# A change to a kernel

A Trainium2 kernel in raw Bass. Each change is traced through the code before it is run; then its result is given, and at the end why.

## The inputs

From the reference program:

~~~python
D_MODEL = 1024
BATCH = 1
SEQ = 512
DEPTH = 2
N_MIXERS = 2
N_A_LAYERS = (DEPTH + 1) // 2
N_B_LAYERS = DEPTH // 2
EPS = 1e-6
HG_HEADS = 6
HG_KDIM = 128
HG_VDIM = 128
HG_CHUNK = 64
HG_F = HG_HEADS * HG_KDIM
HG_V = HG_HEADS * HG_VDIM
MLA_HEADS = 6
MLA_Q_LORA = 384
MLA_KV_LORA = 256
MLA_NOPE = 128
MLA_ROPE = 64
MLA_QK = MLA_NOPE + MLA_ROPE
MLA_VDIM = 128
ROPE_THETA = 10000.0
Q_BLOCK = 128
MEM_LEN = 256
MEM_HEADS = 4
MEM_HDIM = 64
MEM_W = MEM_HEADS * MEM_HDIM
MIX_W = 768
OUT_W = MIX_W + MEM_W
HG_IN_W = 2 * HG_F + 2 * HG_V + MEM_W
MLA_IN_W = MLA_Q_LORA + MLA_KV_LORA + MLA_ROPE + MEM_W
D_FF = 2816
CONV_W = 3
DEPTH_2 = 1
CTX_LEN = 256
GRID_W = 64
W_CONV = 512
W_FNO = 512
N_FGROUPS = 4
N_HEADS = 8
HEAD_DIM = 64
W_ATTN = N_HEADS * HEAD_DIM
WIN_H = 8
WIN_W = 16
Q_BLOCK_W = 16
K_BLOCK_W = 2 * WIN_W
N_BRANCH = 3
NEG_INF = -1e30
D_IN = 4 * W_CONV + 2 * W_FNO + 4 * W_ATTN + N_BRANCH * D_MODEL
KV_LO = 4 * W_CONV + 2 * W_FNO + W_ATTN
def setup_inputs(seed=0):
    out = dict(first_inputs(seed))
    for name, value in second_inputs(seed + 1).items():
        if name != "x":
            out[name + "_2"] = value
    return out
def setup_inputs(seed=0):
    import zlib
    import numpy as np
    out = dict(_drawn_inputs(seed))
    spreads = {}
    factors = {'mix_norm_g': 3.416,
     'ffn_norm_g': 2.847,
     'mem_norm_g': 8.0,
     'mem_q_norm_g': 8.0,
     'mem_k_norm_g': 8.0,
     'conv_b': 2.941,
     'hg_lb_logits': 2.729,
     'hg_out_norm_g': 4.768,
     'mla_qa_norm_g': 8.0,
     'mla_kva_norm_g': 8.0,
     'mla_q_norm_g': 8.0,
     'mla_k_norm_g': 8.0,
     'ctx_2': 8.0,
     'c_ctx_2': 3.944,
     'norm_g_2': 5.454,
     'b_ada_2': 8.0,
     'b_in_2': 8.0,
     'b_conv_2': 64.0,
     'rpb_2': 200.0,
     'w_br_c_2': 2.769}
    for name, (base, spread) in spreads.items():
        noise = np.random.default_rng([zlib.crc32(name.encode()), seed]).standard_normal(out[name].shape)
        drawn = base * np.exp(spread * noise) if base else spread * noise
        out[name] = __import__('jax').numpy.asarray(drawn.astype(out[name].dtype))
    for name, factor in factors.items():
        out[name] = (out[name] * factor).astype(out[name].dtype)
    return out
~~~

## The kernel

This version passes the check below. Parts that the changes do not touch are left out, as marked.

~~~python
from contextlib import ExitStack
import numpy as np
import concourse.bass as bass
from concourse import mybir
from concourse.alu_op_type import AluOpType as ALU
F32, F32R, U32, I32 = mybir.dt.float32, mybir.dt.float32r, mybir.dt.uint32, mybir.dt.int32
ACT = mybir.ActivationFunctionType
AX = mybir.AxisListType.X
P, T, D, KC = 128, 512, 1024, 8
NMEM = 256
FF = 2816
FC = FF // P
HH = 6
# ... lines 14 to 17 left out
KCS = [0, 8, 24, 32]
S_Z0 = 0
S_M = S_Z0 + 6
S_Z0B = S_M + 4
S_O0 = S_Z0B + 7
# ... lines 23 to 25 left out
S_UQ = S_Z1 + 4
S_O1 = S_UQ + 6
# ... lines 28 to 35 left out
S_F = S_BA + 2
# ... lines 37 to 65 left out
        self.eng, self.sem, self.n = eng, sem, 0
# ... lines 67 to 70 left out
def build(nc, dr, out):
# ... lines 72 to 74 left out
    def at(name, off, shape, dt=F32):
# ... lines 76 to 92 left out
    tb = [scr[:, 2, :], scr[:, 3, :]]
    rstd4 = scr[:, 0, :]
    def w(name, kb, shape, dt=F32):
        return at(name, WORK + int(kb * KB), shape, dt)
# ... lines 97 to 102 left out
    memT = w("memT", 60, [P, KC, NMEM])
    msq = w("msq", 68, [P, 3, NMEM])
    mtok = w("mtok", 76, [P, 2, D])
    sqx, rstd2 = w("sqx", 76, [P, T]), w("rstd2", 78, [P, T])
    hq, hk, hb, hgate = (w(n, k, [P, HH, T]) for n, k in (("hq", 0), ("hk", 12), ("hb", 24), ("hgate", 36)))
    hv = w("hv", 48, [P, 4, HH * P])
    hA = w("hA", 60, [P, HH, T])
    qm0 = w("qm0", 72, [P, 2, T])
    km0 = w("km0", 84, [P, 2, NMEM])
    vm0 = w("vm0", 86, [P, 2, NMEM])
    hkT = hk[:].rearrange("p h (c k) -> p h c k", k=P)
    hS = w("hS", 24, [P, 3, HH, P])
# ... lines 115 to 121 stand in the diff
    lh, ll = w("lh", 52, [P, 5, T], F32R), w("ll", 62, [P, 5, T], F32R)
    cosT, sinT = w("cosT", 72, [P, T]), w("sinT", 74, [P, T])
    mv = at("mv", HR, [P, 4, HH * P])
    prm = [at("prm0", HR + 12 * KB, [P, 2, T]), w("prm1", 12, [P, 2, T])]
# ... lines 126 to 130 left out
    oh1, ol1 = w("oh1", 16, [P, HH, T], F32R), w("ol1", 34, [P, HH, T], F32R)
# ... lines 132 to 162 left out
    ps = nc.alloc_psum_tensor("ps", [P, 8, T], F32)
    def cc(name, a=0, n=None):
        return con[:, COFF[name] + a:COFF[name] + a + (n or dict(CON)[name])]
    def vv(name, j=0, n=1):
        return vec[:, VOFF[name] + j:VOFF[name] + j + n]
    nmx, sm, rc = small[:, 0:4], small[:, 4:8], small[:, 8:12]
# ... lines 169 to 176 left out
    with ExitStack() as ctx:
        def sem(name):
            return ctx.enter_context(nc.semaphore(name))
        raw_ready = [sem("raw_ready0"), sem("raw_ready1")]
        hi_ready, lo_ready = sem("hi_ready"), sem("lo_ready")
        used = sem("used")
        emptied = sem("emptied")
        x_in = [sem(f"x_in{i}") for i in range(4)]
        v_in, c_in, k_in, m_in = (sem(n) for n in ("v_in", "c_in", "k_in", "m_in"))
        tr, ev = sem("tr"), sem("ev")
        sq_ready, sq_added, sum_ready, rstd_ready = sem("sq_ready"), sem("sq_added"), sem("sum_ready"), sem("rstd_ready")
        msq_ready, msq_added = sem("msq_ready"), sem("msq_added")
        nx_hi, nx_lo, f_sc = sem("nx_hi"), sem("nx_lo"), sem("f_sc")
        t_ready, thi_ready, split_done = sem("t_ready"), sem("thi_ready"), sem("split_done")
        yn_ready, hn_sq, hn_mm, hn_rstd, hn_done = (sem(n) for n in ("yn_ready", "hn_sq", "hn_mm", "hn_rstd", "hn_done"))
        ch_act, ch_dve = sem("ch_act"), sem("ch_dve")
# ... lines 193 to 205 stand in the diff
        pos_in, rp_d, rp_a, rot_mm, rot_rd = (sem(n) for n in ("pos_in", "rp_d", "rp_a", "rot_mm", "rot_rd"))
        nl_hi, nl_lo, krs, tok_mm, v_ev = (sem(n) for n in ("nl_hi", "nl_lo", "krs", "tok_mm", "v_ev"))
        tok_ready = sem("tok_ready")
        m_mm, m_ev, m_sq, m_rs, m_gain, m_rp = (sem(n) for n in ("m_mm", "m_ev", "m_sq", "m_rs", "m_gain", "m_rp"))
        g_sc, g_mx, g_ex, g_pn, g_tp, g_pt, g_pv = (sem(n) for n in ("g_sc", "g_mx", "g_ex", "g_pn", "g_tp", "g_pt", "g_pv"))
        q_act = sem("q_act")
        ctx_in, b_in, dft_in = sem("ctx_in"), sem("b_in"), sem("dft_in")
        vt_c, vt_tr, vt_ev = sem("vt_c"), sem("vt_tr"), sem("vt_ev")
        df_mm, df_ev, df_w = sem("df_mm"), sem("df_ev"), sem("df_w")
        half_used, half_taken = sem("half_used"), sem("half_taken")
# ... lines 216 to 233 stand in the diff
        def spread(x, h):
            return x.to_broadcast([P, 3 * T // (2 * h), h])
        def rst(r):
            return rstd if r % 2 == 0 else rstd2[:]
        def sqbuf(i):
            return sqacc if i % 2 == 0 else sqx[:]
# ... lines 240 to 246 left out
        def place(pr, k):
            return FLAT.index((pr, k))
        def taken(pr, k):
            return sum(j not in (5, 6, 8) for _, j in FLAT[:place(pr, k) + 1])
        def finished(pr, k):
# ... lines 252 to 260 stand in the diff
        def _(sp):
            def load_x(q):
                sp.dma_start(xtok[:, :, 256 * q:256 * q + 256],
                             dr["x"].rearrange("a (t p) d -> p (a t) d", p=P)[:, :, 256 * q:256 * q + 256]).then_inc(x_in[q], 16)
            def load(s, src):
                if s >= 2:
                    sp.wait_ge(lo_ready, s - 1)
                wd = src.shape[1]
                sp.dma_start(wraw[:, s % 2, 0:wd], src).then_inc(raw_ready[s % 2], 16)
            def load_many(s0, n, dram):
# ... lines 271 to 275 left out
                with sp.Fori(0, (n - i0) // 2) as i:
                    for u in range(2):
                        s = s0 + i0 + u
                        src = dram[bass.ds(2 * i + (i0 + u), 1), :, :].rearrange("a p n -> (a p) n")
                        sp.wait_ge(lo_ready, 2 * i + (s - 1))
                        sp.dma_start(wraw[:, s % 2, 0:wd], src).then_inc(raw_ready[s % 2], 16)
# ... lines 282 to 287 left out
            with sp.Fori(0, (S_O0 - 3) // 2) as i:
                for u in range(2):
                    src = dr["w0"][bass.ds(2 * i + (2 + u), 1), :, :].rearrange("a p n -> (a p) n")
# ... lines 291 to 307 left out
        def _(pe):
            mm = nc.tensor.matmul
            def three(o, wsl, asl, K, moving_w=False):
                for k in range(K):
                    for n, (a, b) in enumerate(((0, 0), (0, 1), (1, 0))):
                        l, r = (wsl(a, k), asl(b, k)) if not moving_w else (asl(b, k), wsl(a, k))
                        last = mm(o, l, r, start=(k == 0 and n == 0), stop=(k == K - 1 and n == 2))
                return last
            def wv(par, cols, width=256, off=0, n=P):
                return lambda a, k: (whi, wlo)[a][:, par, k * cols + off:k * cols + off + n]
            def hv_(k0=0):
                return lambda a, k: (hh, hl)[a][:, k0 + k, :]
            def first_slot(S, q, ready=split_done, act=None, order=range(8)):
                x = act or hv_()
                pe.wait_ge(lo_ready, S + 1)
                for j, k in enumerate(order):
                    pe.wait_ge(ready, q + j + 1)
                    for b in range(2):
                        o, w_ = ps[:, 2 * (S % 2) + b, :], wv(S % 2, 256, off=b * P)
# ... lines 327 to 369 left out
            def plain(par, act=None, K=8):
                a = act or hv_()
                for b in range(2):
                    last = three(ps[:, 2 * par + b, :], wv(par, 256, off=b * P), a, K)
                return last
# ... lines 375 to 390 left out
                    last = nc.tensor.transpose(ps[:, 4 + n % 2, tt * P:(tt + 1) * P], xtok[:, tt, n * P:(n + 1) * P], cc("ident"))
                last.then_inc(tr, 1)
            def norm_sum(n):
# ... lines 394 to 396 left out
                mm(ps[:, 7, :], cc("ones"), tb[1], start=False, stop=True).then_inc(sum_ready, 1)
            def out_slots(S, q, early=False, act=None, order=range(8)):
                x = act or hv_()
                def body(par):
                    return plain(par, x)
                pe.wait_ge(emptied, S - 1 if early else S)
                first_slot(S, q, act=x, order=order)
                slot_loop(S + 1, 2, body, early=early)
                s = S + 3
                pe.wait_ge(emptied, s - 1)
                pe.wait_ge(lo_ready, s + 1)
# ... lines 408 to 413 stand in the diff
                pe.wait_ge(lo_ready, s + 1)
                plain(s % 2).then_inc(used, 1)
            first_slot(S_Z0, 0, nx_lo)
            norm_sum(0)
            pe.wait_ge(m_in, 16)
            for n in range(4):
                pe.wait_ge(ev, 8 + n - 1)
                for j in range(4):
                    k, mt = 2 * n + j // 2, j % 2
                    last = nc.tensor.transpose(ps[:, 4 + n % 2, j * P:(j + 1) * P], mtok[:, mt, k * P:(k + 1) * P], cc("ident"))
# ... lines 424 to 429 left out
            mm(ps[:, 4, 0:NMEM], cc("ones"), msq[:, 2, :], start=True, stop=True).then_inc(sum_ready, 1)
# ... lines 431 to 443 left out
                nc.tensor.transpose(ps[:, 5, 48 + tt:49 + tt], rstdn[0:1, tt * P:(tt + 1) * P], cc("ident")[0:1, 0:1])
# ... lines 445 to 449 left out
                def act(a, k):
                    return (mh, ml)[a][l][:, k, :]
# ... lines 452 to 468 left out
            def hn_sums(r, mats):
                if r >= 2:
                    pe.wait_ge(hn_rstd, r - 1)
                for j, m in enumerate(mats):
                    i = HN_AT[r] + j
                    pe.wait_ge(hn_sq, i + 1)
                    lhs, rhs = m(i)
                    mm(ps[:, 4 + r % 2, :], lhs, rhs, start=(j == 0), stop=(j == len(mats) - 1)).then_inc(hn_mm, 1)
            def whole(name):
                return lambda i: (cc(name), sqbuf(i))
# ... lines 479 to 487 left out
            pe.wait_ge(emptied, S_Z0B + 3)
            for k in range(8):
                for hf in range(2):
# ... lines 491 to 495 left out
                    for h in range(3 * hf, 3 * hf + 3):
                        for c in range(4):
# ... lines 498 to 501 left out
                            elif k < 7:
                                mm(ps[0:64, h, t], hk[:, h, t], hq[:, h, t], start=True, stop=True)
                                last = mm(ps[64:128, h, u], hk[:, h, u], hq[:, h, u], start=True, stop=True)
                            else:
                                last = mm(ps[0:64, h, u], hk[:, h, t], hq[:, h, u], start=True, stop=True)
                    last.then_inc(lv_mm, 1)
                s, b = S_Z0B + 3 + k // 2, k % 2
                if b == 0:
                    pe.wait_ge(emptied, s)
                    pe.wait_ge(lo_ready, s + 1)
                last = three(ps[:, 6 + b, :], wv(s % 2, 256, off=b * P), hv_(), 8)
# ... lines 513 to 587 stand in the diff
                with pe.Fori(0, 4) as i:
                    for n in range(2):
                        s = S_D + 2 * n
                        pe.wait_ge(emptied, 4 * i + (s - 2))
                        for hf in range(2):
                            pe.wait_ge(lo_ready, 4 * i + (s + hf + 1))
# ... lines 594 to 601 left out
                            last.then_inc(used, 1)
# ... lines 603 to 605 left out
            pe.wait_ge(lo_ready, S_Z1 + 2)
            plain((S_Z1 + 1) % 2).then_inc(used, 1)
# ... lines 608 to 610 left out
            pe.wait_ge(lo_ready, S_Z1 + 3)
            plain(S_Z1 % 2).then_inc(used, 1)
# ... lines 613 to 620 left out
            def job(pr, k):
# ... lines 622 to 646 left out
                elif k < 7:
                    for a_ in range(2):
                        tt = 2 * (k - 5) + a_
# ... lines 650 to 667 left out
                        last = nc.tensor.transpose(ps[:, bank, x * P:(x + 1) * P], rstd4[:, x * P:(x + 1) * P], cc("ident"))
# ... lines 669 to 674 left out
            def step_scores(n):
                if n < 8:
                    hp, t = n // 4, slice(n % 4 * P, n % 4 * P + P)
# ... lines 678 to 691 left out
            def step_pv(n):
                if n < 8:
                    hp, t = n // 4, slice(n % 4 * P, n % 4 * P + P)
# ... lines 695 to 701 left out
                if i == 0:
                    pe.wait_ge(t_ready, Q_Y1 + 2 * pr + 2)
# ... lines 704 to 710 left out
            hn_sums(H_C1 + 1, [whole("ones")] * 2)
            pe.wait_ge(m_gain, 1)
            mm(ps[:, 6, :], cc("rot"), z1[:, 7, :], start=True, stop=True).then_inc(rot_mm, 1)
            pe.wait_ge(emptied, S_Z1 + 4)
            pe.wait_ge(hn_done, H_QM1 + 2)
            step_scores(0).then_inc(g_sc, 1)
            pe.wait_ge(hn_rstd, H_C1 + 2)
# ... lines 718 to 736 stand in the diff
                        job(pr, k)
                if n:
                    for e in range(2):
# ... lines 740 to 742 left out
                        for c in range(chunks(n - 1)):
                            last = nc.tensor.transpose(ps[:, 4 + e, c * P:(c + 1) * P], prm[(n - 1) % 2][:, e, c * P:(c + 1) * P], cc("ident"))
                        last.then_inc(g_tp, 1)
                if n >= 17:
# ... lines 747 to 753 stand in the diff
                        pe.wait_ge(m_ev, taken(n // 4 - 1, 11))
                        pe.wait_ge(m_rp, 2 * (n // 4) + 2)
                    step_scores(n + 1).then_inc(g_sc, 1)
                if n:
# ... lines 758 to 775 stand in the diff
                if n >= 2:
                    pe.wait_ge(ev, 12 + n - 1)
                for j in range(4):
                    k, mt = 2 * n + j // 2, j % 2
                    last = nc.tensor.transpose(ps[:, 4 + n % 2, j * P:(j + 1) * P], ctok[:, mt, k * P:(k + 1) * P], cc("ident"))
# ... lines 781 to 784 left out
            slot_loop(S_QKV, 2, plain, q=Q_H2)
            ctx_tr(2)
            ctx_tr(3)
            pe.wait_ge(lo_ready, S_QKV + 3)
            pe.wait_ge(emptied, S_QKV + 1)
            plain(S_QKV % 2).then_inc(used, 1)
            pe.wait_ge(msq_added, 16)
            mm(ps[:, 6, 0:NMEM], cc("ones"), csq[:, 2, :], start=True, stop=True).then_inc(sum_ready, 1)
            def kv_ctx(par):
                pe.wait_ge(split_done, Q_CTX + 8)
# ... lines 795 to 803 left out
            for u in range(2):
# ... lines 805 to 809 left out
                for j in (2 * u, 2 * u + 1):
                    pe.wait_ge(vt_c, j + 1)
                    for q in range(3):
# ... lines 813 to 815 left out
                        for i in range(4 if q < 2 else 2):
                            src = vtmp[:, j % 2, (4 * q + i) * P:(4 * q + i + 1) * P] if q < 2 else wvc[:, j, i * P:(i + 1) * P]
                            last = nc.tensor.transpose(ps[:, 6 + n % 2, i * P:(i + 1) * P], src, cc("ident"))
                        last.then_inc(vt_tr, 1)
            def win_scores(p):
                cb, hp = p // 4, p % 4
# ... lines 822 to 831 left out
            def win_pv(p):
                cb, hp = p // 4, p % 4
# ... lines 834 to 853 left out
                            last = nc.tensor.transpose(ps[:, 6 + e, c * P:(c + 1) * P], pr2[:, e, c * P:(c + 1) * P], cc("ident"))
# ... lines 855 to 920 left out
                    last = nc.tensor.transpose(ps[:, k % 2, tt * P:(tt + 1) * P], yT[:, k, tt * P:(tt + 1) * P], cc("ident"))
                last.then_inc(y_tr, 1)
        @block.gpsimd
        def _(pool):
# ... lines 925 to 990 left out
            def bias(p):
                cb, hp = p // 4, p % 4
                off = (0, -8, -8, -16)[cb] + 16
# ... lines 994 to 1010 left out
        def _(act):
# ... lines 1012 to 1030 left out
            def conv_upto(n):
                while state["conv"] <= min(n, NS - 1):
                    conv(state["conv"])
                    state["conv"] += 1
            def hi(dst, src=None, wd=T):
                q = state["q"]
                act.wait_ge(t_ready, q + 1)
                A(dst, (src if src is not None else tb[q % 2])[:, 0:wd], ACT.Copy).then_inc(thi_ready, 1)
                state["q"] += 1
# ... lines 1040 to 1093 left out
            def hn_sq_(r, tiles):
                for j, (wait, x) in enumerate(tiles):
                    i = HN_AT[r] + j
                    if wait:
                        wait()
                    if i >= 2:
                        act.wait_ge(hn_mm, i - 1)
                    A(sqbuf(i), x, ACT.Square).then_inc(hn_sq, 1)
            def hn_ln(r, scale, eps):
                act.wait_ge(hn_mm, HN_AT[r + 1])
                if r >= 2:
# ... lines 1105 to 1119 stand in the diff
                conv_upto(S_M + 2 * l + 3)
            for l in range(2):
                hn_ln(H_KM + l, 1.0 / 64, cc("e1"))
            act.wait_ge(g_dve, 1)
# ... lines 1124 to 1170 stand in the diff
                for j in range(4):
                    conv_upto(S + j + 1)
                    for k in (2 * j, 2 * j + 1):
                        i = 8 * n + k
# ... lines 1175 to 1181 left out
                        A(tb[k % 2], xT[:, k, :], ACT.Square).then_inc(sq_ready, 1)
# ... lines 1183 to 1186 left out
            def ffn_up(S, layer):
# ... lines 1188 to 1191 left out
                with act.Fori(0, 11) as i:
                    for u in range(2):
# ... lines 1194 to 1197 left out
                        for ab in range(2):
# ... lines 1199 to 1201 left out
                            A(scr[:, 2 * u + ab, :], ps[:, 2 * par + ab, :], ACT.Identity, bias=vec[:, bass.ds(2 * i + col, 1)],
                              scale=vec[:, bass.ds(2 * i + wc, 1)]).then_inc(f_acc, 1)
# ... lines 1204 to 1274 left out
            def job(pr, k):
                if k in (5, 6):
# ... lines 1277 to 1281 left out
                    for a in range(2):
                        tt = 2 * (k - 5) + a
                        last = A(mv[:, tt, pr * 256:(pr + 1) * 256], ps[:, FB + place(pr, k) % 2, 256 * a:256 * a + 256], ACT.Copy,
                                 scale=rtok[:, tt:tt + 1])
# ... lines 1286 to 1444 left out
        def _(dve):
            V = nc.vector
            TT, TS, STT = V.tensor_tensor, V.tensor_scalar, V.scalar_tensor_tensor
            link = Chain(dve, ch_dve)
            state = {"q": 0, "pend": None}
            def flush():
                if state["pend"] is None:
                    return
                q, src, dh, dl = state["pend"]
                dve.wait_ge(thi_ready, q + 1)
                TT(dl, src, dh.bitcast(F32), ALU.subtract).then_inc(split_done, 1)
                state["pend"] = None
            def split(emit, dh, dl, src=None, wd=T):
                q = state["q"]
                t = (src if src is not None else tb[q % 2])[:, 0:wd]
                if q >= 2:
                    dve.wait_ge(split_done, q - 1)
                emit(t).then_inc(t_ready, 1)
                state["q"] += 1
                flush()
                state["pend"] = (q, t, dh, dl)
# ... lines 1466 to 1500 left out
            def copy(dst, src):
                return TS(dst, src, 1.0, None, ALU.mult)
            def hn_apply(r, ops):
                dve.wait_ge(hn_rstd, r + 1)
                for n, (dst, src, g) in enumerate(ops):
                    ins = STT(out=dst, in0=src, scalar=g, in1=rst(r), op0=ALU.mult, op1=ALU.mult)
                ins.then_inc(hn_done, 1)
            def take_z0(s):
# ... lines 1509 to 1515 left out
                else:
                    dst, n = (hq, 0) if j < 3 else (hk, 6) if j < 6 else (qm0, 18) if j < 10 else (hgate, 20)
# ... lines 1518 to 1586 left out
            dve.wait_ge(g_act, 3)
            for k in range(8):
                for hf in range(2):
                    dve.wait_ge(lv_mm, 2 * k + hf + 1)
                    if k == 0:
# ... lines 1592 to 1596 left out
                        STT(out=q, in0=q, scalar=SC, in1=hb[:, 3 * hf:3 * hf + 3, :], op0=ALU.mult, op1=ALU.mult).then_inc(lv_q, 1)
# ... lines 1598 to 1601 left out
                    right = pairs(hq, hf, h)[:, :, h:2 * h]
# ... lines 1603 to 1605 left out
                    src = ps[:, 3 * hf:3 * hf + 3, :].rearrange("p a t -> p (a t)").rearrange("p (c g t) -> p c g t", c=12, t=2 * h)[:, :, :, h:2 * h]
                    dst = hA[:, 3 * hf:3 * hf + 3, :].rearrange("p a t -> p (a t)").rearrange("p (c g t) -> p c g t", c=12, t=2 * h)[:, :, :, h:2 * h]
                    V.copy_predicated(dst, msk.unsqueeze(1).to_broadcast([P, 12, n, h]), src).then_inc(lv_cp, 1)
                if k % 2:
# ... lines 1610 to 1619 stand in the diff
                        ins = STT(out=hS[:, c, n, :], in0=hS[:, c - 1, n, :], scalar=chunk_decay[:, n * 4 + c:n * 4 + c + 1], in1=kvp,
                                  op0=ALU.mult, op1=ALU.add)
# ... lines 1622 to 1669 stand in the diff
                dve.wait_ge(raw_ready[s % 2], 16 * (s // 2 + 1))
                V.tensor_copy(whi[:, s % 2, :], wraw[:, s % 2, :]).then_inc(hi_ready, 1)
            sq_count = {S_O0 + 5: 16, S_D0 + 17: 24, S_O1 + 5: 32, S_D1 + 17: 40}
            def out_proj(S, n, gate=None, nx=None, g=None):
# ... lines 1674 to 1691 left out
                dve.wait_ge(half_used, n // 2 + 1)
# ... lines 1693 to 1823 left out
            V.tensor_copy(identr[:], cc("ident"))
# ... lines 1825 to 1882 left out
            B_AX, B_AB, B_AC, B_AZ, B_FU, B_FZ, B_Q, B_K, B_V, B_CZ, B_GA, B_GF, B_GC = 0, 4, 8, 12, 16, 20, 24, 28, 32, 36, 40, 48, 56
# ... lines 1884 to 2142 left out
def kernel(**inputs):
# ... lines 2144 to 2147 left out
    for name, a in layout({k: np.asarray(v) for k, v in inputs.items()}).items():
        a = np.ascontiguousarray(a)
        arrays["in_" + name] = a
        dr[name] = nc.dram_tensor("in_" + name, a.shape, mybir.dt.from_np(a.dtype), kind="ExternalInput").ap()
# ... lines 2152 to 2154 left out
~~~

## The check

Each version is built for the chip and then run in the instruction-level simulator with its race detector on. The run must end, and the outputs must be finite and agree with the reference within bounds. A version can fail by a data race, a semaphore race, a deadlock, NaN or inf, wrong values, a read of memory that it has not written, or a refusal by the build. The simulator fills memory that was never written with NaN and refuses most reads of bytes that still belong to an earlier tile.

## Change 1, to the kernel above

~~~diff
--- before.py
+++ after.py
@@ -115,7 +115,8 @@
     oh0, ol0 = w("oh0", 36, [P, KC, T], F32R), w("ol0", 60, [P, KC, T], F32R)
     gh = w("gh", 0, [P, FC, T], F32R)
     gl = w("gl", 44, [P, FC, T], F32R)
-    pr0, pt0 = w("pr0", 0, [P, 3, T]), [w("pt00", 12, [P, 4, T]), w("pt01", 24, [P, 4, T])]
+    prm0 = [w(f"prm0{i}", 80 + 2 * i, [P, 2, NMEM]) for i in range(2)]
+    ptm0 = w("ptm0", 14, [P, 2, 2, P])
     z1 = w("z1", 0, [P, 8, T])
     mqn, mqr, mkn, mkr = (w("mqn", 16, [P, HH, T]), w("mqr", 28, [P, 3, T]), w("mkn", 34, [P, HH, T]),
                           w("mkr", 46, [P, 3, T]))
@@ -193,13 +194,14 @@
         f_acc, f_tap, f_conv, f_silu, f_g, f_hi, f_lo = (sem(n) for n in ("f_acc", "f_tap", "f_conv", "f_silu", "f_g", "f_hi", "f_lo"))
         g_act, g_dve = sem("g_act"), sem("g_dve")
         lv_k, lv_q, lv_t, lv_mm, lv_cp = (sem(n) for n in ("lv_k", "lv_q", "lv_t", "lv_mm", "lv_cp"))
-        st_tr, st_tc, st_kv, st_s = (sem(n) for n in ("st_tr", "st_tc", "st_kv", "st_s"))
-        ho_mm, ho_cp = sem("ho_mm"), sem("ho_cp")
+        st_tr, st_ta, st_td, st_kv, st_s = (sem(n) for n in ("st_tr", "st_ta", "st_td", "st_kv", "st_s"))
+        ho_mm, ho_u, ho_sq, ho_sum, ho_rs = (sem(n) for n in ("ho_mm", "ho_u", "ho_sq", "ho_sum", "ho_rs"))
+        y_t, y_hi, y_lo = sem("y_t"), sem("y_hi"), sem("y_lo")
+        e_sc, e_mx, e_ex, e_pn, e_tp, e_pt, e_pv = (
+            sem(n) for n in ("e_sc", "e_mx", "e_ex", "e_pn", "e_tp", "e_pt", "e_pv"))
         ada_in = [sem(f"ada_in{i}") for i in range(3)]
         cs_zero = sem("cs_zero")
         ada_used, ada_cs, ada_row, ada_t, mod_ready = (sem(n) for n in ("ada_used", "ada_cs", "ada_row", "ada_t", "mod_ready"))
-        sc_ready, mx_ready, ex_ready, pn_ready, tp_ready, pt_ready, pv_done, o_read = (
-            sem(n) for n in ("sc_ready", "mx_ready", "ex_ready", "pn_ready", "tp_ready", "pt_ready", "pv_done", "o_read"))
         bm_ready, ctx_used = sem("bm_ready"), sem("ctx_used")
         w_sc, w_mx, w_ex, w_pn, w_tp, w_pt, w_pv, w_o = (
             sem(n) for n in ("w_sc", "w_mx", "w_ex", "w_pn", "w_tp", "w_pt", "w_pv", "w_o"))
@@ -216,18 +218,16 @@
         y_tr, y_ev, out_done = sem("y_tr"), sem("y_ev"), sem("out_done")
         block = ctx.enter_context(nc.Block())
         Q_MEM = 0
-        Q_Y0 = Q_MEM + 16
-        Q_Y1 = Q_Y0 + 8
+        Q_Y1 = Q_MEM + 16
         Q_H2 = Q_Y1 + 8
         Q_CTX = Q_H2 + 8
         Q_BC = Q_CTX + 8
         Q_BA = Q_BC + 4
         Q_BF = Q_BA + 4
         Q_M2 = Q_BF + 4
-        A_M0, G_M0 = 0, 0
         W_FILL = S_QKV + 7
-        H_KM, H_HG, H_QM0, H_QM1, H_C1 = 0, 2, 8, 10, 12
-        HN_IN = [1] * 12 + [3, 2]
+        H_KM, H_QM0, H_QM1, H_C1 = 0, 2, 4, 6
+        HN_IN = [1] * 6 + [3, 2]
         HN_AT = [sum(HN_IN[:i]) for i in range(len(HN_IN) + 1)]
         def pairs(x, hf, h):
             return x[:, 3 * hf:3 * hf + 3, :].rearrange("p a t -> p (a t)").rearrange("p (g t) -> p g t", t=2 * h)
@@ -252,9 +252,6 @@
             return sum(j not in (2, 6) for _, j in FLAT[:place(pr, k) + 1])
         def chunks(n):
             return 2 if n < 8 else (n - 8) % 4 + 1
-        def units(kind):
-            if kind == "mem":
-                return [(2, h // 2, h % 2 == 1 and tt == 3) for h in range(4) for tt in range(4)]
         def fill_bank(m):
             return ps[:, m % 3, :]
         @block.sync
@@ -408,6 +405,32 @@
                 for b in range(2):
                     three(ps[:, 2 * (s % 2) + b, :], wv(s % 2, 256, off=b * P),
                           x, 8).then_inc((half_used, used)[b], 1)
+            def out_part(s, j0, j1, order, ready, q, act):
+                for j in range(j0, j1):
+                    k = order[j]
+                    pe.wait_ge(ready, q + j + 1)
+                    for b in range(2):
+                        o, w_ = ps[:, 2 * (s % 2) + b, :], wv(s % 2, 256, off=b * P)
+                        mm(o, w_(0, k), act(0, k), start=(j == 0), stop=False)
+                        mm(o, w_(0, k), act(1, k), start=False, stop=False)
+                        last = mm(o, w_(1, k), act(0, k), start=False, stop=(j == 7))
+                return last
+            def out_rest(S, order, ready, q, act):
+                pe.wait_ge(lo_ready, S + 2)
+                out_part(S + 1, 0, 2, order, ready, q, act)
+                out_part(S, 6, 8, order, ready, q, act).then_inc(used, 1)
+                out_part(S + 1, 2, 8, order, ready, q, act).then_inc(used, 1)
+                pe.wait_ge(emptied, S + 1)
+                pe.wait_ge(lo_ready, S + 3)
+                plain(S % 2, act).then_inc(used, 1)
+                pe.wait_ge(emptied, S + 2)
+                pe.wait_ge(lo_ready, S + 4)
+                s = S + 3
+                for b in range(2):
+                    three(ps[:, 2 * (s % 2) + b, :], wv(s % 2, 256, off=b * P), act, 8).then_inc((half_used, used)[b], 1)
+            Y0_ORDER = (0, 1, 2, 3, 4, 6, 5, 7)
+            def y0_act(a, k):
+                return (oh0, ol0)[a][:, k, :]
             def mid_slot(s):
                 if s > 1:
                     pe.wait_ge(emptied, s - 1)
@@ -513,75 +536,98 @@
                 if b:
                     last.then_inc(used, 1)
             pe.wait_ge(lv_cp, 16)
-            for n in range(HH):
+            for j in range(2):
+                hn_sums(H_QM0 + j, [whole("b64")])
+            def key_transposes(n):
                 pe.wait_ge(lv_k, 13 + n // 3)
                 if n >= 2:
-                    pe.wait_ge(st_tc, n - 1)
+                    pe.wait_ge((st_ta, st_td)[n % 2], n // 2)
                 for c in range(3):
                     last = nc.tensor.transpose(ps[:, n % 2, c * P:(c + 1) * P], hk[:, n, c * P:(c + 1) * P], cc("ident"))
                 last.then_inc(st_tr, 1)
-            for n in range(HH):
-                pe.wait_ge(st_tc, n + 1)
+            def key_values(n):
+                pe.wait_ge((st_ta, st_td)[n % 2], n // 2 + 1)
                 if n >= 2:
                     pe.wait_ge(st_s, n - 1)
+                else:
+                    pe.wait_ge(emptied, S_O0)
                 for c in range(3):
-                    last = mm(ps[:, 2 + n % 2, c * P:(c + 1) * P], hkT[:, n, c, :], hv[:, c, n * P:(n + 1) * P],
+                    last = mm(ps[:, 6 + n % 2, c * P:(c + 1) * P], hkT[:, n, c, :], hv[:, c, n * P:(n + 1) * P],
                               start=True, stop=True)
                 last.then_inc(st_kv, 1)
-            for h in range(HH):
-                if h == 0:
-                    pe.wait_ge(st_tc, HH)
+            def head_out(h):
                 pe.wait_ge(st_s, h + 1)
                 if h >= 2:
-                    pe.wait_ge(ho_cp, h - 1)
+                    pe.wait_ge(ho_u, h - 1)
+                    pe.wait_ge(ho_sq, h - 1)
                 for c in range(4):
                     t = slice(c * P, (c + 1) * P)
-                    last = mm(ps[:, h % 2, t], hv[:, c, h * P:(h + 1) * P], hA[:, h, t], start=True, stop=(c == 0))
+                    last = mm(ps[:, 2 + h % 2, t], hv[:, c, h * P:(h + 1) * P], hA[:, h, t], start=True, stop=(c == 0))
                     if c:
-                        last = mm(ps[:, h % 2, t], hS[:, c - 1, h, :], hq[:, h, t], start=False, stop=True)
+                        last = mm(ps[:, 2 + h % 2, t], hS[:, c - 1, h, :], hq[:, h, t], start=False, stop=True)
                 last.then_inc(ho_mm, 1)
-                if h >= 1:
-                    hn_sums(H_HG + h - 1, [whole("ones")])
-            hn_sums(H_HG + 5, [whole("ones")])
-            for j in range(2):
-                hn_sums(H_QM0 + j, [whole("b64")])
-            def attention(kind, U0, G0, scores, pv, ready=None):
-                us = units(kind)
-                for n in range(len(us) + 3):
-                    if n < len(us):
-                        u = U0 + n
-                        if n == 0 and ready:
-                            ready()
-                        if u >= 3:
-                            pe.wait_ge(ex_ready, u - 2)
-                        scores(n, 4 + u % 3).then_inc(sc_ready, 1)
-                    if 2 <= n < len(us) + 2:
-                        u = U0 + n - 2
-                        pe.wait_ge(pn_ready, u + 1)
-                        if u >= 2:
-                            pe.wait_ge(pt_ready, u - 1)
-                        b = (7, 3)[u % 2]
-                        for j in range(us[n - 2][0]):
-                            last = nc.tensor.transpose(ps[:, b, j * P:(j + 1) * P], pr0[:, u % 3, j * P:(j + 1) * P], cc("ident"))
-                        last.then_inc(tp_ready, 1)
-                    if n >= 3 and us[n - 3][2]:
-                        g = G0 + us[n - 3][1]
-                        pe.wait_ge(pt_ready, U0 + n - 2)
-                        pv(us[n - 3][1], g % 2).then_inc(pv_done, 1)
-            def mem_attention(q, kmm, vmm):
-                def scores(n, b):
-                    h, tt = n // 4, n % 4
-                    r = slice(64 * (h % 2), 64 * (h % 2) + 64)
-                    return mm(ps[:, b, 0:NMEM], q[r, h // 2, tt * P:(tt + 1) * P], kmm[r, h // 2, :], start=True, stop=True)
-                def pv(g, b):
-                    for h in (2 * g, 2 * g + 1):
-                        for c in range(2):
-                            last = mm(ps[64 * (h % 2):64 * (h % 2) + 64, b, :], vmm[:, c, h * 64:(h + 1) * 64],
-                                      pt0[h % 2][:, c, :], start=(c == 0), stop=(c == 1))
-                    return last
-                attention("mem", A_M0, G_M0, scores, pv, lambda: pe.wait_ge(hn_done, H_QM0 + 2))
-            mem_attention(qm0, km0, vm0)
-            out_slots(S_O0, Q_Y0, act=lambda a, k: (oh0, ol0)[a][:, k, :])
+            def head_sum(h):
+                pe.wait_ge(ho_sq, h + 1)
+                if h >= 2:
+                    pe.wait_ge(y_lo, Y0_ORDER.index(h - 2) + 1)
+                else:
+                    pe.wait_ge(hn_done, H_QM0 + h + 1)
+                mm(ps[:, 4 + h % 2, :], cc("ones"), sqbuf(h), start=True, stop=True).then_inc(ho_sum, 1)
+            def mem_scores(n):
+                t = slice(n % 4 * P, n % 4 * P + P)
+                for e in range(2):
+                    r = slice(64 * e, 64 * e + 64)
+                    last = mm(ps[:, e, 0:NMEM], qm0[r, n // 4, t], km0[r, n // 4, :], start=True, stop=True)
+                last.then_inc(e_sc, 1)
+            def mem_transposes(n):
+                if n == 0:
+                    pe.wait_ge(st_s, HH)
+                else:
+                    pe.wait_ge(e_pt, n)
+                for e in range(2):
+                    pe.wait_ge(e_pn, 2 * n + e + 1)
+                    for c in range(2):
+                        last = nc.tensor.transpose(ps[:, 6, (2 * e + c) * P:(2 * e + c + 1) * P], prm0[n % 2][:, e, c * P:(c + 1) * P], cc("ident"))
+                last.then_inc(e_tp, 1)
+            def mem_values(n):
+                t = slice(n % 4 * P, n % 4 * P + P)
+                pe.wait_ge(e_pt, n + 1)
+                if n == 4:
+                    pe.wait_ge(y_lo, Y0_ORDER.index(6) + 1)
+                for c in range(2):
+                    for e in range(2):
+                        h = 2 * (n // 4) + e
+                        last = mm(ps[64 * e:64 * e + 64, 7, t], vm0[:, c, h * 64:(h + 1) * 64], ptm0[:, e, c, :],
+                                  start=(c == 0), stop=(c == 1))
+                last.then_inc(e_pv, 1)
+            key_transposes(0)
+            for n in range(HH):
+                if n + 1 < HH:
+                    key_transposes(n + 1)
+                key_values(n)
+            head_out(0)
+            pe.wait_ge(hn_done, H_QM0 + 2)
+            mem_scores(0)
+            for n in range(9):
+                if n < 5:
+                    head_out(n + 1)
+                if n < 6:
+                    head_sum(n)
+                else:
+                    if n == 6:
+                        pe.wait_ge(ho_u, 6)
+                        pe.wait_ge(ho_sq, 6)
+                        pe.wait_ge(lo_ready, S_O0 + 1)
+                    out_part(S_O0, 2 * n - 12, 2 * n - 10, Y0_ORDER, y_lo, 0, y0_act)
+                if n:
+                    mem_transposes(n - 1)
+                if n < 7:
+                    pe.wait_ge(e_ex, 2 * n + 2)
+                    mem_scores(n + 1)
+                if n:
+                    mem_values(n - 1)
+            pe.wait_ge(e_ex, 16)
+            out_rest(S_O0, Y0_ORDER, y_lo, 0, y0_act)
             def ffn(S_U, S_D, layer):
                 slot_loop(S_U, 22, plain, raw=(2 * layer + 1, 2 * layer + 1, S_U - 1))
                 pe.wait_ge(f_lo, 22 * layer + 11)
@@ -718,19 +764,9 @@
             for tt in range(4):
                 last = nc.tensor.transpose(ps[:, 7, tt:tt + 1], rstd2[0:1, tt * P:(tt + 1) * P], cc("ident")[0:1, 0:1])
             last.then_inc(tok_mm, 1)
-            Y_ORDER = (6, 7, 0, 1, 2, 3, 4, 5)
-            def y_act(a, k):
+            Y1_ORDER = (6, 7, 0, 1, 2, 3, 4, 5)
+            def y1_act(a, k):
                 return (oh1, ol1)[a][:, k, :] if k < 6 else (ohm, olm)[a][:, k - 6, :]
-            def out_part(s, j0, j1):
-                for j in range(j0, j1):
-                    k = Y_ORDER[j]
-                    pe.wait_ge(split_done, Q_Y1 + j + 1)
-                    for b in range(2):
-                        o, w_ = ps[:, 2 * (s % 2) + b, :], wv(s % 2, 256, off=b * P)
-                        mm(o, w_(0, k), y_act(0, k), start=(j == 0), stop=False)
-                        mm(o, w_(0, k), y_act(1, k), start=False, stop=False)
-                        last = mm(o, w_(1, k), y_act(0, k), start=False, stop=(j == 7))
-                return last
             for n in range(21):
                 if n < 20:
                     for pr, k in JOBS[n + 1]:
@@ -747,7 +783,7 @@
                     if n == 17:
                         pe.wait_ge(m_ev, taken(2, 11))
                         pe.wait_ge(lo_ready, S_O1 + 1)
-                    out_part(S_O1, *((0, 2), (2, 4), (4, 5), (5, 6))[n - 17])
+                    out_part(S_O1, *((0, 2), (2, 4), (4, 5), (5, 6))[n - 17], Y1_ORDER, split_done, Q_Y1, y1_act)
                 if n < 19:
                     pe.wait_ge(g_ex, 2 * n + 2)
                     if n >= 7 and n % 4 == 3:
@@ -758,18 +794,7 @@
                     pe.wait_ge(g_pt, 2 * n)
                     step_pv(n - 1).then_inc(g_pv, 1)
             pe.wait_ge(g_ex, 40)
-            pe.wait_ge(lo_ready, S_O1 + 2)
-            out_part(S_O1 + 1, 0, 2)
-            out_part(S_O1, 6, 8).then_inc(used, 1)
-            out_part(S_O1 + 1, 2, 8).then_inc(used, 1)
-            pe.wait_ge(emptied, S_O1 + 1)
-            pe.wait_ge(lo_ready, S_O1 + 3)
-            plain(S_O1 % 2, y_act).then_inc(used, 1)
-            pe.wait_ge(emptied, S_O1 + 2)
-            pe.wait_ge(lo_ready, S_O1 + 4)
-            for b in range(2):
-                three(ps[:, 2 * ((S_O1 + 3) % 2) + b, :], wv((S_O1 + 3) % 2, 256, off=b * P),
-                      y_act, 8).then_inc((half_used, used)[b], 1)
+            out_rest(S_O1, Y1_ORDER, split_done, Q_Y1, y1_act)
             ffn(S_U1, S_D1, 1)
             norm_sum(4)
             def ctx_tr(n):
@@ -1105,15 +1130,6 @@
                     act.wait_ge(hn_done, r - 1)
                 link(A(rst(r), ps[:, 4 + r % 2, :], ACT.Ln, bias=eps, scale=scale))
                 A(rst(r), rst(r), ACT.Exp, scale=-0.5).then_inc(hn_rstd, 1)
-            def hn_pipe(items):
-                for n in range(len(items) + 1):
-                    if n < len(items):
-                        items[n][1]()
-                    if n:
-                        r, _, scale, eps, then = items[n - 1]
-                        hn_ln(r, scale, eps)
-                        if then:
-                            then()
             for l in range(2):
                 conv_upto(S_M + 2 * l + 2)
                 hn_sq_(H_KM + l, [(lambda: act.wait_ge(emptied, S_M + 2 * l + 1), (km0, km1)[l][:].rearrange("p a b -> p (a b)"))])
@@ -1124,47 +1140,65 @@
             A(lbx[:, 0:18], lbx[:, 0:18], ACT.Exp).then_inc(g_act, 1)
             A(hk[:], hk[:], ACT.Sigmoid).then_inc(g_act, 1)
             A(hq[:], hq[:], ACT.Silu).then_inc(g_act, 1)
-            for s in range(S_Z0B + 2, S_O0 + 1):
+            for s in range(S_Z0B + 2, S_Z0B + 6):
                 conv_upto(s)
-            conv_upto(S_O0 + 1)
-            for n in range(HH):
+            act.wait_ge(emptied, S_Z0B + 4)
+            for j in range(2):
+                hn_sq_(H_QM0 + j, [(None, qm0[:, j, :])])
+            conv_upto(S_O0)
+            act.wait_ge(emptied, S_Z0B + 6)
+            A(hgate[:, 0:4, :], hgate[:, 0:4, :], ACT.Silu).then_inc(g_act, 1)
+            def keys_by_token(n):
                 act.wait_ge(st_tr, n + 1)
-                A(hkT[:, n, 0:3, :], ps[:, n % 2, 0:3 * P].rearrange("p (c k) -> p c k", k=P), ACT.Copy).then_inc(st_tc, 1)
+                A(hkT[:, n, 0:3, :], ps[:, n % 2, 0:3 * P].rearrange("p (c k) -> p c k", k=P), ACT.Copy).then_inc(st_ta, 1)
+            def query_root(j):
+                b = ps[:, 4 + j, :]
+                act.wait_ge(hn_mm, HN_AT[H_QM0 + j + 1])
+                link(A(b, b, ACT.Ln, bias=cc("e64"), scale=1.0))
+                A(b, b, ACT.Exp, scale=-0.5).then_inc(hn_rstd, 1)
+            def head_square(h):
+                act.wait_ge(ho_mm, h + 1)
+                if h >= 2:
+                    act.wait_ge(ho_sum, h - 1)
+                A(sqbuf(h), ps[:, 2 + h % 2, :], ACT.Square).then_inc(ho_sq, 1)
+            def head_hi(h):
+                act.wait_ge(y_t, h + 1)
+                A(oh0[:, h, :], ps[:, 4 + h % 2, :], ACT.Copy).then_inc(y_hi, 1)
+            def mem_hi(hp):
+                act.wait_ge(e_pv, 4 * hp + 4)
+                A(oh0[:, 6 + hp, :], ps[:, 7, :], ACT.Copy).then_inc(y_hi, 1)
+            keys_by_token(0)
             act.wait_ge(emptied, S_O0)
-            A(hgate[:], hgate[:], ACT.Silu).then_inc(g_act, 1)
+            A(hgate[:, 4:6, :], hgate[:, 4:6, :], ACT.Silu).then_inc(g_act, 1)
             nc.scalar.preload_act_table_set("natural_log_exp_and_others")
-            hn_pipe([(H_HG + h, lambda h=h: hn_sq_(H_HG + h, [(lambda: act.wait_ge(ho_cp, h + 1), hA[:, h, :])]), 1.0 / P, cc("e1"),
-                      (lambda h=h: hi(oh0[:, h - 1, :])) if h else None) for h in range(HH)] +
-                    [(H_QM0 + j, lambda j=j: hn_sq_(H_QM0 + j, [(None, qm0[:, j, :])]), 1.0, cc("e64"),
-                      None if j else lambda: hi(oh0[:, 5, :])) for j in range(2)])
-            def attention(kind, U0, G0, prb, evac, pvbuf, xh, chunk):
-                us = units(kind)
-                for n in range(len(us) + 4):
-                    if n < len(us):
-                        u = U0 + n
-                        wd = us[n][0] * P
-                        act.wait_ge(mx_ready, u + 1)
-                        if u >= 3:
-                            act.wait_ge(tp_ready, u - 2)
-                        A(prb[:, u % 3, 0:wd], ps[:, 4 + u % 3, 0:wd], ACT.Exp, bias=nmx[:, u % 4:u % 4 + 1],
-                          accum_out=sm[:, u % 4:u % 4 + 1]).then_inc(ex_ready, 1)
-                    if 2 <= n < len(us) + 2:
-                        m = n - 2
-                        u = U0 + m
-                        act.wait_ge(tp_ready, u + 1)
-                        w_ = pvbuf(m)
-                        if w_:
-                            act.wait_ge(pv_done, w_)
-                        dst, src = evac(m, ps[:, (7, 3)[u % 2], :])
-                        A(dst, src, ACT.Copy).then_inc(pt_ready, 1)
-                    if n >= 4 and us[n - 4][2]:
-                        hi(xh[:, chunk + us[n - 4][1], :])
-            def mem_att():
-                def evac(m, b):
-                    h, tt = m // 4, m % 4
-                    return pt0[h % 2][:, 0:2, tt * P:(tt + 1) * P], b[:, 0:256].rearrange("p (c t) -> p c t", t=P)
-                attention("mem", A_M0, G_M0, pr0, evac, lambda m: G_M0 + 1 if m >= 8 else G_M0, oh0, 6)
-            mem_att()
+            keys_by_token(2)
+            query_root(0)
+            keys_by_token(4)
+            query_root(1)
+            head_square(0)
+            for n in range(9):
+                if n < 8:
+                    act.wait_ge(e_mx, n + 1)
+                    if n >= 2:
+                        act.wait_ge(e_tp, n - 1)
+                    for e in range(2):
+                        c = 2 * (n % 2) + e
+                        A(prm0[n % 2][:, e, :], ps[:, e, 0:NMEM], ACT.Exp, bias=nmx[:, c:c + 1],
+                          accum_out=sm[:, c:c + 1]).then_inc(e_ex, 1)
+                if 1 <= n < 7:
+                    head_hi(n - 1)
+                if n == 5:
+                    mem_hi(0)
+                if n < 5:
+                    head_square(n + 1)
+                b = ps[:, 4 + n % 2, :]
+                if n < 6:
+                    act.wait_ge(ho_sum, n + 1)
+                    link(A(b, b, ACT.Ln, bias=cc("e1"), scale=1.0 / P))
+                    A(b, b, ACT.Exp, scale=-0.5).then_inc(ho_rs, 1)
+                if n == 4:
+                    conv_upto(S_O0 + 1)
+            mem_hi(1)
             def out_proj(S, n, g=None):
                 conv_upto(S + 1)
                 conv_upto(S + 2)
@@ -1610,10 +1644,13 @@
                     take_z0(S_Z0B + 3 + k // 2)
             dve.wait_ge(lv_t, 14)
             link(V.tensor_copy(chunk_decay.rearrange("p (h c) -> p h c", c=4), hb[:].rearrange("p h (c t) -> p h c t", t=P)[:, :, :, P - 1]))
-            for n in range(HH):
+            def keys_by_token(n):
+                dve.wait_ge(st_tr, n + 1)
+                V.tensor_copy(hkT[:, n, 0:3, :], ps[:, n % 2, 0:3 * P].rearrange("p (c k) -> p c k", k=P)).then_inc(st_td, 1)
+            def states(n):
                 dve.wait_ge(st_kv, n + 1)
                 for c in range(3):
-                    kvp = ps[:, 2 + n % 2, c * P:(c + 1) * P]
+                    kvp = ps[:, 6 + n % 2, c * P:(c + 1) * P]
                     if c == 0:
                         ins = copy(hS[:, 0, n, :], kvp)
                     else:
@@ -1622,48 +1659,64 @@
                     if c < 2:
                         link(ins)
                 ins.then_inc(st_s, 1)
-            dve.wait_ge(g_act, 4)
+            def query_norm(j):
+                dve.wait_ge(hn_rstd, H_QM0 + j + 1)
+                STT(out=qm0[:, j, :], in0=qm0[:, j, :], scalar=vv("mq0"), in1=ps[:, 4 + j, :], op0=ALU.mult, op1=ALU.mult).then_inc(hn_done, 1)
             def gated(h):
-                split(lambda t: TT(t, hA[:, h, :], hgate[:, h, :], ALU.mult), oh0[:, h, :], ol0[:, h, :])
-            for h in range(HH):
                 dve.wait_ge(ho_mm, h + 1)
-                V.tensor_copy(hA[:, h, :], ps[:, h % 2, :]).then_inc(ho_cp, 1)
-                if h >= 1:
-                    hn_apply(H_HG + h - 1, [(hA[:, h - 1, :], hA[:, h - 1, :], vv("hgo"))])
-                    dve.wait_ge(hn_done, H_HG + h)
-                    gated(h - 1)
-            hn_apply(H_HG + 5, [(hA[:, 5, :], hA[:, 5, :], vv("hgo"))])
-            dve.wait_ge(hn_done, H_HG + 6)
-            gated(5)
-            flush()
-            for j in range(2):
-                hn_apply(H_QM0 + j, [(qm0[:, j, :], qm0[:, j, :], vv("mq0"))])
-            def attention(kind, U0, G0, prb, consume):
-                us = units(kind)
-                for n in range(len(us) + 4):
-                    if n < len(us):
-                        u = U0 + n
-                        wd = us[n][0] * P
-                        dve.wait_ge(sc_ready, u + 1)
-                        V.tensor_reduce(nmx[:, u % 4:u % 4 + 1], ps[:, 4 + u % 3, 0:wd], AX, ALU.max,
-                                        negate=True).then_inc(mx_ready, 1)
-                    if 1 <= n < len(us) + 1:
-                        u = U0 + n - 1
-                        wd = us[n - 1][0] * P
-                        dve.wait_ge(ex_ready, u + 1)
-                        link(V.reciprocal(rc[:, u % 4:u % 4 + 1], sm[:, u % 4:u % 4 + 1]))
-                        x = prb[:, u % 3, 0:wd]
-                        TS(x, x, rc[:, u % 4:u % 4 + 1], None, ALU.mult).then_inc(pn_ready, 1)
-                    if n >= 4 and us[n - 4][2]:
-                        g = us[n - 4][1]
-                        dve.wait_ge(pv_done, G0 + g + 1)
-                        consume(g, (G0 + g) % 2)
-            def take(c, xh, xl):
-                def f(g, b):
-                    split(lambda t: copy(t, ps[:, b, :]), xh[:, c + g, :], xl[:, c + g, :])
-                return f
-            attention("mem", A_M0, G_M0, pr0, take(6, oh0, ol0))
-            flush()
+                if h in (0, 4):
+                    dve.wait_ge(g_act, 4 + h // 4)
+                if h >= 2:
+                    dve.wait_ge(y_t, h - 1)
+                dve.wait_ge(ho_sq, h + 1)
+                TT(tb[h % 2], ps[:, 2 + h % 2, :], hgate[:, h, :], ALU.mult).then_inc(ho_u, 1)
+            def head_norm(h):
+                b = ps[:, 4 + h % 2, :]
+                dve.wait_ge(ho_rs, h + 1)
+                dve.wait_ge(ho_u, h + 1)
+                STT(out=b, in0=tb[h % 2], scalar=vv("hgo"), in1=b, op0=ALU.mult, op1=ALU.mult).then_inc(y_t, 1)
+            def low(k, bank_, n):
+                dve.wait_ge(y_hi, n + 1)
+                TT(ol0[:, k, :], ps[:, bank_, :], oh0[:, k, :].bitcast(F32), ALU.subtract).then_inc(y_lo, 1)
+            keys_by_token(1)
+            states(0)
+            keys_by_token(3)
+            states(1)
+            keys_by_token(5)
+            states(2)
+            query_norm(0)
+            states(3)
+            query_norm(1)
+            states(4)
+            states(5)
+            gated(0)
+            for n in range(9):
+                if n < 8:
+                    c = 2 * (n % 2)
+                    dve.wait_ge(e_sc, n + 1)
+                    V.tensor_reduce(nmx[:, c:c + 2], ps[:, 0:2, 0:NMEM], AX, ALU.max, negate=True).then_inc(e_mx, 1)
+                if 1 <= n < 7:
+                    head_norm(n - 1)
+                if n < 8:
+                    dve.wait_ge(e_ex, 2 * n + 2)
+                    link(V.reciprocal(rc[:, c:c + 2], sm[:, c:c + 2]))
+                    for e in range(2):
+                        x = prm0[n % 2][:, e, :]
+                        TS(x, x, rc[:, c + e:c + e + 1], None, ALU.mult).then_inc(e_pn, 1)
+                if n < 5:
+                    gated(n + 1)
+                if 1 <= n < 6:
+                    low(n - 1, 4 + (n - 1) % 2, n - 1)
+                if n == 5:
+                    low(6, 7, 5)
+                if n == 6:
+                    low(5, 5, 6)
+                if n:
+                    dve.wait_ge(e_tp, n)
+                    if n >= 2:
+                        dve.wait_ge(e_pv, n - 1)
+                    V.tensor_copy(ptm0[:].rearrange("p e c t -> p (e c t)"), ps[:, 6, :]).then_inc(e_pt, 1)
+            low(7, 7, 7)
             def round_slot(s):
                 dve.wait_ge(used, s - 1)
                 dve.wait_ge(sq_ready, sq_count[s])
~~~

### Trace

1. Hunks in order.
 - Buffers: `pr0`/`pt0` go; `prm0` takes WORK 80–84 KB, `ptm0` 14–16 KB.
 - Semaphores: `st_tc`, `ho_cp` and the eight attention ones go; `st_ta/st_td`, four `ho_*`, three `y_*` and seven `e_*` come.
 - Constants: `Q_Y0` is dropped, H_ renumbered to 0, 2, 4, 6, `HN_IN` shortened; `units` goes.
 - PE: `out_part`/`out_rest` are shared; the state phase uses banks 0, 1, 6, 7, heads 2, 3, sums 4, 5, memory scores 0, 1, transposes 6, values 7.
 - PE, layer 1: it calls the shared helpers with `Y1_ORDER`.
 - ACT and DVE: rewritten to match; `hn_pipe` goes.

2. Do the SBUF overlays hold? `hq` is 0–12, `hk` 12–24, `hgate` 36–48, `hv` 48–60, `hA` 60–72, `qm0` 72–76, `sqx` 76–78, `rstd2` 78–80, `km0` 84–86. `oh0` is 36–52, `ol0` 60–76. `ptm0` covers head 1 of `hk`/`hkT`; its first write is on DVE after `states(5)`, which waited `st_kv` 6, so `key_values(1)` is over. `prm0` fits between `rstd2` and `km0`. `mtok` (76–84) was read by transposes long before. Lines 97–102 are left out and could place another buffer there.

3. `oh0[:, h]` overwrites `hgate` head h. `head_hi(h)` waits `y_t` h+1, and `head_norm(h)` waits `ho_u` h+1, so the gate was read. `ol0[:, k]` covers `hA` head k; `low(k)` follows `gated(k)`, which waited `ho_mm`. `oh0[:, 6]` covers `hv` chunk 0; `mem_hi(0)` is issued at ACT n=5, after `head_square(5)` waited `ho_mm` 6. `ol0[:, 6]` is `qm0[:, 0]`: `low(6)` waits `y_hi` 6, from `mem_hi(0)` after `e_pv` 4, so scores 0–3 are done. `ol0[:, 7]` follows `e_pv` 8.

4. Are the new early reads of `qm0` and `hgate` in time? The slots are S_Z0=0, S_M=6, S_Z0B=10, S_O0=17. In `take_z0`, `qm0` is j=9, hence slot 13; ACT waits `emptied` 14. `hgate` is slots 14–16; `emptied` 16 covers blocks 0–3, and `emptied` 17 blocks 4–5. The two Silus raise `g_act` to 4 and 5; `gated(0)` and `gated(4)` wait exactly those.

5. Query norms. `hn_sq_` uses i=2 (sqacc) after `hn_mm` 1 and i=3 (sqx) after `hn_mm` 2. The sums land in banks 4 and 5 after `lv_cp` 16. `query_root(0)` waits `hn_mm` 3, raising `hn_rstd` to 3; `query_norm(0)` waits 3 and raises `hn_done` to 3. `head_sum(0)` waits `hn_done` 3 and `head_sum(1)` 4, so the banks are free. The squares now run during the level loop; whether unseen lines use sqacc or sqx as scratch there is not shown.

6. Could the state phase lock? PE order is kt0, kt1, kv0, kt2, kv1, kt3, kv2, kt4, kv3, kt5, kv4, kv5. kt2 needs `st_ta` 1, kt3 `st_td` 1, kt4 `st_ta` 2, kt5 `st_td` 2. DVE runs key copy 1, states 0, copy 3, states 1, copy 5, states 2. Copy 5 needs kt5, after kv3, which needs `st_s` 2 from states 1, already issued. ACT's copy 4 stands behind `query_root(0)`, whose sums precede every key transpose. Banks 6 and 7 are taken after `emptied` 17. No cycle appears.

7. Head pipeline, first trips. `head_out(0)` gives `ho_mm` 1; ACT squares it, `ho_sq` 1; DVE `gated(0)` waits `ho_sq` 1, so the two never read the bank together. `head_out(2)` waits `ho_u` 1 and `ho_sq` 1 before reusing bank 2. `gated(2)` waits `y_t` 1 before reusing tb[0]. `head_square(2)` waits `ho_sum` 1 before sqacc.

8. Is `y_lo` order right? ACT's `y_hi` sequence is 0, 1, 2, 3, 4, then 6 (mem_hi(0)) at n=5, 5 at n=6, and 7 at the end. DVE lows wait `y_hi` 1–5, then `low(6,7,5)` waits 6, `low(5,5,6)` 7, `low(7,7,7)` 8. That equals `Y0_ORDER`. `head_sum(2..5)` wait `y_lo` 1..4, so banks 4 and 5 have been read by both engines.

9. Memory attention. Exp(n) waits `e_mx` n+1 and `e_tp` n-1, so `prm0[n%2]` is free. `mem_scores(n+1)` waits `e_ex` 2n+2. Bank 6 is rewritten only after `e_pt` n; `ptm0` only after `e_pv` n-1. First entry to bank 6 waits `st_s` 6. In bank 7 the pairs of units write partition halves 0–63 and 64–127. By the Trainium skill's PSUM page a starting matmul clears bits only over the quadrants it writes, and finished columns need no bits, so the interleaved starts are harmless. At n=4 the PE waits `y_lo` 6, after both readers of the first group.

10. Middle trip, n=5, for a cycle. PE: `head_sum(5)` needs `ho_sq` 6 (ACT n=4) and `y_lo` 4 (DVE n=4); transposes(4), scores(6) after exp(5), values(4) after `y_lo` 6. ACT: exp(5), `head_hi(4)`, `mem_hi(0)` on `e_pv` 4, given by PE trip 4. DVE: `head_norm(4)`, `low(4)`, `low(6)`, then the copy on `e_tp` 5. None waits on a later trip of another.
  DVE n=4 runs `gated(5)`, needing `head_out(5)`, issued first in PE trip 4 behind `ho_u` 4. That closes too.

11. Output projection. Slot 17 is odd, banks 2 and 3; at n=6 PE waits `ho_u` 6, `ho_sq` 6, `lo_ready` 18. Parts (0,2), (2,4), (4,6) need `y_lo` up to 6, which trips 5–6 of DVE give. Slot 18 uses banks 0 and 1 after `e_ex` 16. ACT's `conv_upto(18)` at n=4 comes before `out_rest` needs `lo_ready` 19; slot 16 was used long before. Later waits 18 and 19 on `emptied` match slots 19 and 20.

12. Counts after the phase. Both DVE split and ACT `hi` lose eight steps, and Q_Y1 falls by eight to 16; tb parity stays. H_C1 gives HN_AT 6, formerly 12: the same parity for `sqbuf` and `rst`. `hn_done` and `hn_rstd` lose six each, as H does.

13. Operand legality. `head_norm` has in0 tb in SBUF and in1 one PSUM bank; `low` and `gated` have one PSUM input each. All PSUM writes by ACT and DVE are 4-byte, as the PSUM page demands. `tensor_reduce` over `[P,2,256]` gives two columns, `nmx[:, c:c+2]`. The RAW pairs Ln→Exp and reciprocal→TS carry `link`.

14. Weighing. No fault has been found in the printed lines. The riskiest new accesses are ACT's write of `oh0[:, 6]` over `hv`, closed by `act.wait_ge(ho_mm, h + 1)` at h=5, and bank 7's reuse, closed by `pe.wait_ge(y_lo, Y0_ORDER.index(6) + 1)`. The remaining risk is a race through the left-out lines on 80–84 KB or sqacc. The forecast is a pass.

Verdict before the run: it passes the check (chance of passing: 80 in 100).

### Result

The version passed the check. It also gave the right result on a Trainium2 chip.

## Why change 1 passed

A near version failed with a data race:

~~~text
PsumBankConflict: PSUM bank conflict (core 0): DVE READ(ps) and the earlier Activation READ(ps) both use PSUM bank 2, partitions 0-31, and nothing orders them: the earlier instruction is Activation instruction #100 and engine DVE is only synchronized with Activation instructions through #99.
Prior Instruction I-7439 : ACT Activation wait:S[ho_mm]>=1 out=[dt.float32@scr_59_set:[[2048, 128], [1, 512]]] in=[dt.float32@ps_set+1024:[[4096, 128], [1, 512]], 0, 1, 0] func=ActivationFunctionType.Square  update:S[ho_sq]++1
[cut]
~~~

From that version to this one (the hunks that bear on the fault; 6 others are left out):

~~~diff
--- before.py
+++ after.py
@@ -1686,4 +1669,5 @@
                 if h >= 2:
                     dve.wait_ge(y_t, h - 1)
+                dve.wait_ge(ho_sq, h + 1)
                 TT(tb[h % 2], ps[:, 2 + h % 2, :], hgate[:, h, :], ALU.mult).then_inc(ho_u, 1)
             def head_norm(h):
~~~

The easiest place to break is the sharing of one head's bank by two reading engines. `head_out(0)` fills bank 2 and raises `ho_mm` to 1, which frees both ACT's `A(sqbuf(h), ps[:, 2 + h % 2, :], ACT.Square)` and DVE's `TT(tb[h % 2], ps[:, 2 + h % 2, :], hgate[:, h, :], ALU.mult)`. `dve.wait_ge(ho_sq, h + 1)` puts the multiply after the Square.

The near version lacks that line. Its message names the Square of head 0: `wait:S[ho_mm]>=1`, input at `ps_set+1024`, which is bank 2, and the update of `ho_sq`. The DVE reader is not printed; it is likely the multiply in `gated(0)`. DVE was synchronized with ACT only through #99 and the Square is #100; #99 is likely the Exp that `query_norm(1)` waits for through `hn_rstd`. The six other hunks are not printed; the one shown is the one marked as bearing on the fault.

The deciding rule stands in the message and in the Trainium skill's page on PSUM: two engines may not use one bank and quadrant at once, reads against reads included. The near version on a chip: not run; that page measured such pairs as raising the error.

The next write of the same bank, by the head two later, is ordered by `ho_u` and `ho_sq`, both waited in `head_out`.

The trace in hindsight. The forecast was right. Step 7 decided it: `gated(0)` waits `ho_sq` 1, so Square and multiply never meet in the bank. Step 14 ranked other accesses as riskiest, but the closing line was already in step 7.

Step 11 is false in one count: "need `y_lo` up to 6, which trips 5–6 of DVE give". Trips 1 to 5 give `y_lo` 1 to 6: one low in each of trips 1 to 4, and `low(4)` and `low(6)` in trip 5. Trip 6 gives 7. The ordering still holds.

Steps 2 and 5 left doubts on left-out lines: another buffer at 80–84 KB, and scratch use of sqacc or `sqx` during the level loop. The pass settles both for the checker.

To carry over. When a change lets two engines read the same bank and quadrant of a matmul's PSUM output directly instead of through an SBUF copy, check that a semaphore orders the two reads, since both waiting on the matmul alone leaves a bank conflict.
